# Two-layer transformer trunk with latent and differential attention and gated feed-forward

A Trainium2 kernel in raw Bass, and a series of changes to it. Each change is traced through the code, then its result is given.

SP streams 194 weight units into the two slots of `w_raw`, and Pool splits each into `w_hi` and `w_lo`, so that PE forms each weight product from three matmuls. Attention runs over four head pairs: a prologue, a loop of three `mid` bodies and an `end` body, in which PE, ACT and DVE walk the same list of steps for projection, scores, softmax, transposes and the product with V. PSUM is split by bank, with scores in banks 0 to 3, projections in 4 and 5, transposes in 6 and the head output in 7. Most head outputs go through the single buffer `ost` to `o_dram` and are loaded into `h` for the output product, and the feed-forward part then runs in eleven groups that accumulate into `a`. All order between engines, and between engines and DMAs, comes from counting semaphores whose thresholds are computed from unit, chunk and step numbers.

## The inputs

The reference program's inputs, by name, type and shape:

~~~text
x: float32 [1, 1024, 1024]
g_attn_pre: float32 [2, 1024]
g_attn_post: float32 [2, 1024]
g_ffn_pre: float32 [2, 1024]
g_ffn_post: float32 [2, 1024]
mla_w_down: float32 [1, 1024, 704]
mla_g_q_lat: float32 [1, 384]
mla_w_uq: float32 [1, 384, 1536]
mla_g_kv_lat: float32 [1, 256]
mla_w_ukv: float32 [1, 256, 2048]
mla_w_o: float32 [1, 1024, 1024]
shared_g_kv: float32 [1024]
shared_w_kv: float32 [1024, 2048]
diff_w_q: float32 [1, 1024, 1024]
diff_lambda: float32 [1, 4, 64]
diff_g_subln: float32 [1, 128]
diff_w_o: float32 [1, 1024, 1024]
ffn_w_up: float32 [2, 1024, 5632]
ffn_conv_w: float32 [2, 3, 5632]
ffn_conv_b: float32 [2, 5632]
ffn_w_down: float32 [2, 2816, 1024]
~~~

## The kernel

This version passes the check below. Parts that the changes do not touch are left out, as marked.

~~~python
import math
from contextlib import ExitStack
import concourse.bass as bass
from concourse import mybir
F32 = mybir.dt.float32
F32R = mybir.dt.float32r
BF16 = mybir.dt.bfloat16
ALU = mybir.AluOpType
ACT = mybir.ActivationFunctionType
AX = mybir.AxisListType
P = 128
T = 1024
D = 1024
KT = D // P
HB = 512
HEADS = D // 128
PAIRS = HEADS // 2
DFF = 11 * D // 4
HT = DFF // P
QT = 3 * D // 8 // P
KVT = D // 4 // P
LT = QT + KVT + 1
GROUPS = HT // 2
NJ = T // 256
NORM_EPS = 1e-6
SUBLN_EPS = 1e-5
LAMBDA_INIT = 0.8 - 0.6 * math.exp(-0.3 * 1)
MASKED = -(2.0 ** 100)
MLA_SCALE = (128 + 64) ** -0.5
DIFF_SCALE = 64 ** -0.5
U_LAT = LT
U_MLA = 2 + 4 * (PAIRS - 1) + 2
U_WO = KT
U_FFN = 2 * HT + HT
U_DIFF = 2 + 6 * (PAIRS - 1) + 4
PHASES = [("lat", U_LAT), ("mla", U_MLA), ("wo0", U_WO), ("ffn0", U_FFN),
          ("diff", U_DIFF), ("wo1", U_WO), ("ffn1", U_FFN)]
UNIT0 = {}
UNITS = 0
# ... lines 40 to 42 left out
SMALL = {}
# ... lines 44 to 49 left out
NSMALL = _at
# ... lines 51 to 70 left out
    def take(n):
        while chunks and n > 0:
            c = chunks.pop(0)
            order.append(c)
            n -= c[0] == "C"
# ... lines 76 to 111 left out
def prologue_order(kind):
    if kind == "mla":
        return [("C", 1, "K", 0, ()), ("C", 1, "K", 1, ()), ("C", 1, "Q", 0, ()), ("C", 1, "Q", 1, (0,)),
                ("C", 1, "E", 0, ()), ("C", 1, "E", 1, (1,)), ("R", 1, "E")]
    return [("C", 1, "K", 0, ()), ("C", 1, "K", 1, (0,)), ("R", 1, "K"),
            ("C", 1, "Q", 0, ()), ("C", 1, "Q", 1, (1,)), ("R", 1, "Q")]
# ... lines 118 to 129 left out
def rotated(s):
    return s[-1] is not None and s[0] == "C" and (s[2] == "E" or ROT["kind"] == "diff")
ROT = {"kind": "mla"}
class Body:
    def __init__(self, kind, order):
        ROT["kind"] = kind
        self.steps, self.n = numbered(order)
        self.release = {}
        for s, c in self.steps:
            if s[0] == "C":
                for u in s[4]:
                    self.release[u] = c.get("C", 0) + 1
    def get(self, k):
        return self.n.get(k, 0)
def bodies(kind):
    pro = Body(kind, prologue_order(kind))
    mid = Body(kind, head_order(kind, 0, False) + head_order(kind, 1, False))
    end = Body(kind, head_order(kind, 0, True) + head_order(kind, 1, True))
    return pro, mid, end
MLA_B = bodies("mla")
DIFF_B = bodies("diff")
def total(bs, k):
    return bs[0].get(k) + (PAIRS - 1) * bs[1].get(k) + bs[2].get(k)
def trunk(nc, xT, W, small, conv, lam_in, cos_in, sin_in, consts, outT):
    ctx = ExitStack()
    with ctx:
        SLOT = 4096
        small_cols = 960
        base = nc.sbuf_base
        ctx.enter_context(nc.sbuf_tensor("arena", [P, 51 * 1024 + small_cols], F32))
        base = nc.sbuf_base - (51 * 1024 + small_cols) * 4
        def at(name, slot, n, dt=F32, shape=None):
            return nc.alloc_sbuf_tensor_at(name, shape or [P, n, 1024], dt, offset=base + slot * SLOT)
        w_raw = at("w_raw", 0, 2)
# ... lines 164 to 182 left out
        m["mla"] = dict(
            K=[at("mk0", 12, 2, F32R), at("mk1", 36, 2, F32R)],
            Q=[at("mq0", 14, 2, F32R), at("mq1", 38, 2, F32R)],
            E=at("mqe", 40, 2, F32R), V=at("mv", 22, 4, F32R, [P, 2, KT, 256]),
            PT=at("mpt", 34, 2, F32R), prob=at("mprob", 42, 4), prob1=None,
            raw=at("mraw", 46, 1), t1=at("mt1", 47, 1), sw=at("msw", 48, 1),
            cos=at("mcos", 49, 1), sin=at("msin", 50, 1), ost=at("most", 26, 2, F32R))
        m["diff"] = dict(
            K=[at("dk0", 28, 2, F32R), at("dk1", 30, 2, F32R)],
            Q=[at("dq0", 32, 2, F32R), at("dq1", 34, 2, F32R)],
            V=at("dv", 22, 4, F32R, [P, 2, KT, 256]),
            PT=at("dpt", 26, 2, F32R), prob=at("dprob", 36, 4), prob1=at("dprob1", 40, 2),
# ... lines 195 to 197 left out
        off = [base + 51 * SLOT]
        def tiny(name, cols, dt=F32, width=4):
            t = nc.alloc_sbuf_tensor_at(name, [P, cols], dt, offset=off[0])
            off[0] += (cols * width + 31) // 32 * 32
            return t
        ident = tiny("ident", 128)
        ones = tiny("ones", 128)
        mask_q = tiny("mask_q", 256, BF16, 2)
        mask_k = tiny("mask_k", 256, BF16, 2)
        par = tiny("par", NSMALL)
        cv = tiny("cv", HT * 8)
        nb = tiny("nb", 8)
        sums = tiny("sums", 8)
        rec = tiny("rec", 8)
        lamb = tiny("lamb", 4)
        gate = tiny("gate", 1)
        eps = tiny("eps", 2)
        assert off[0] <= base + 51 * SLOT + small_cols * 4
        cst = at("cst", 22, 1)
        lam_raw = nc.alloc_sbuf_tensor_at("lam_raw", [P, 256], F32, offset=base + 23 * SLOT)
        lam_mul = nc.alloc_sbuf_tensor_at("lam_mul", [P, 128], F32, offset=base + 24 * SLOT)
        ps = ctx.enter_context(nc.psum_tensor("ps", [P, 8 * HB], F32))
        def bank(b, n=1):
            return ps[:, b * HB:(b + n) * HB]
        o_dram = nc.dram_tensor("o_dram", (HEADS, P, 2048), F32, kind="Internal").ap()
        x_dram = nc.dram_tensor("x_dram", (P, KT * T), F32, kind="Internal").ap()
        def sem(name):
            return ctx.enter_context(nc.semaphore(name))
# ... lines 226 to 251 left out
        CH = {"lat": 0}
# ... lines 253 to 256 left out
        KINDS = {"mla": MLA_B, "diff": DIFF_B}
        STORED = {"mla": HEADS - 2, "diff": HEADS - 1}
        X_IN = {1: 32, 2: 32, 3: 48, 4: 48}
        SQ0 = {"wo0": 1, "ffn0": 2 + 2 * KT, "wo1": 3 + 3 * KT, "ffn1": 4 + 5 * KT}
        SS = [1 + 2 * KT, 2 + 3 * KT, 3 + 5 * KT, 4 + 6 * KT]
        ASQ0 = {"wo0": 0, "ffn0": 2 * KT, "wo1": 3 * KT, "ffn1": 5 * KT}
        def slot_of(kind, name, parity):
            if kind == "mla":
                return {"E": 1}.get(name, 1 - parity)
            return {"K": 0, "Q": 1}[name]
        def unit_of(kind, prologue, s):
            name, parity = s[2], s[1]
            if kind == "mla":
                if prologue:
                    return 1 if name == "E" else 0
                return {"V": 0, "E": 3}.get(name, 1 + parity)
            if prologue:
                return 0 if name == "K" else 1
            return {"V": 0, "K": 2 + 2 * parity, "Q": 3 + 2 * parity}[name]
        def counts(kind, body, i):
            pro, mid, _ = KINDS[kind]
            if body is pro:
                return {k: att0(kind, k) for k in "SMTPRCNWA"}
            return {k: att0(kind, k) + pro.get(k) + i * mid.get(k) for k in "SMTPRCNWA"}
        def chunk_bank(kind, body, c):
            pro = KINDS[kind][0]
            return bank(4 + ((0 if body is pro else pro.get("C")) + c) % 2)
        def att0(kind, k):
            return 0 if kind == "mla" else total(MLA_B, k)
        NORM_TILES = [(half, k) for half in range(2) for k in range(KT)]
        def gain(name, k):
            c = SMALL[name] + k
            return par[:, c:c + 1]
        def half_of(t, k, half):
            return t[:, k, half * HB:(half + 1) * HB]
        def products(pe, out, pairs, done):
            n = len(pairs)
            for i, (wh, wl, xh, xl) in enumerate(pairs):
                pe.matmul(out, wh, xh, start=i == 0, stop=False)
                pe.matmul(out, wh, xl, start=False, stop=False)
                last = pe.matmul(out, wl, xh, start=False, stop=i == n - 1)
            last.then_inc(done, 1)
        def blk(slot, b):
            return w_hi[:, slot, b * P:(b + 1) * P], w_lo[:, slot, b * P:(b + 1) * P]
        @block.sync
        def _(sp):
            for s in range(2):
                sp.dma_start(w_raw[:, s, :], W[s, :, :]).then_inc(w_loaded[s], 16)
            with sp.Fori(1, UNITS // 2) as i:
                for s in range(2):
                    sp.wait_ge(w_split, 2 * i + s - 1)
                    sp.dma_start(w_raw[:, s, :], W[bass.ds(2 * i + s, 1), :, :].rearrange("a p n -> p (a n)")
                                 ).then_inc(w_loaded[s], 16)
            for n, (half, k) in enumerate(NORM_TILES):
                sp.wait_ge(x_new, 3 * 16 + n + 1)
                sp.dma_start(outT[:, k, half * HB:(half + 1) * HB], half_of(x, k, half)).then_inc(x_out, 16)
            sp.wait_ge(x_out, 16 * len(NORM_TILES))
        @block.gpsimd
        def _(pool):
            def split(slot, unit, free=None, g=None):
                pool.wait_ge(w_loaded[slot], 8 * (unit - slot) + 16)
                if g is not None:
                    name, width, k0, order_no = g
                    n = 1024 // width
                    v = w_raw[:, slot, :].rearrange("p (k m) -> p k m", k=n)
                    c = SMALL[name] + k0
                    pool.tensor_tensor(v, v, par[:, c:c + n].unsqueeze(2).broadcast_to([P, n, width]),
                                       ALU.mult).then_inc(w_gained, 1)
                    pool.wait_ge(w_gained, order_no + 1)
                if free is not None:
                    pool.wait_ge(free[0], free[1])
                if not isinstance(unit, int):
                    pool.tensor_tensor(gate[:, 0:1], ones[:, 0:1], ones[:, 0:1], ALU.mult)
                pool.tensor_copy(w_hi[:, slot, :], w_raw[:, slot, :]).then_inc(w_hi_done, 1)
                pool.wait_ge(w_hi_done, unit + 1)
                pool.tensor_tensor(w_lo[:, slot, :], w_raw[:, slot, :], w_hi[:, slot, :].bitcast(F32),
                                   ALU.subtract).then_inc(w_split, 1)
            def norm_help(n, first=False, tails=True):
                def add(i, half, k):
                    if first:
                        return
                    pool.wait_ge(a_normed, (n - 1) * 16 + i + 1)
                    pool.tensor_tensor(half_of(x, k, half), half_of(x, k, half), half_of(a, k, half),
                                       ALU.add).then_inc(x_new, 1)
                def tail(i, half, k):
                    pool.wait_ge(h_hi, n * 16 + i + 1)
                    pool.tensor_tensor(half_of(h, 2 * k + 1, half), hf[:, 0, (i % 2) * HB:(i % 2 + 1) * HB],
                                       half_of(h, 2 * k, half).bitcast(F32), ALU.subtract).then_inc(h_lo, 1)
                if not first:
                    pool.wait_ge(x_in, X_IN[n])
                for k in range(KT):
                    add(k, 0, k)
# ... lines 349 to 355 left out
            def pairs_free(ch, q):
                return [(proj_done, ch + 4 * q + 3), (proj_done, ch + 4 * q + 4)]
            def attention(kind, before, norm=None):
                u0, ch = UNIT0[kind], CH[kind]
                pro, mid, end = KINDS[kind]
                gained = [0]
                def g(body_unit, part):
# ... lines 363 to 369 left out
                    return (name, 256 if sort[0] == "V" else 128, KT // 2 if sort == "Vb" else 0)
                def one(slot, unit, free, gg):
                    split(slot, unit, free, None if gg is None else gg + (unit - u0,))
                for u in range(2):
# ... lines 374 to 378 left out
                def body(i, b, n_units, skip):
                    cb = c1 + i * mid.get("C")
                    for u in range(skip, n_units):
                        if u >= 2:
                            free = (proj_done, cb + b.release[u - 2])
                        else:
                            free = (proj_done, cb - mid.get("C") + mid.release[nu - 2 + u])
                        one(u % 2, u0 + 2 + i * nu + u, free, g(u, "mid"))
# ... lines 387 to 394 left out
            def out_product(name, before):
                u0, ch = UNIT0[name], CH[name]
                for u in range(2):
                    split(u, u0 + u, before[u])
                with pool.Fori(1, KT // 2) as q:
                    free = pairs_free(ch, q - 1)
                    for u in range(2):
                        split(u, u0 + 2 * q + u, free[u])
                return pairs_free(ch, KT // 2 - 1)
            def ffn(layer, before):
                u0, up0, dn0 = UNIT0[f"ffn{layer}"], 4 * HT * layer, 8 * GROUPS * layer
                for u in range(2):
                    split(u, u0 + u, before[u])
                norm_help(2 * layer + 1)
                pool.memset(a[:, :, :], 0.0).then_inc(acc_zero, 1)
                for u in range(2):
                    split(u, u0 + 2 + u, (up_done, up0 + 3 + u))
                def group(i):
                    ui = u0 + 4 + 6 * (i - 1)
                    up, dn = up0 + 8 * i, dn0 + 8 * (i - 1)
                    split(0, ui, (up_done, up))
                    split(1, ui + 1, (up_done, up) if isinstance(i, int) else (dn_done, dn))
                    split(0, ui + 2, (up_done, up + 3))
                    split(1, ui + 3, (up_done, up + 4))
                    split(0, ui + 4, (dn_done, dn + 4))
                    split(1, ui + 5, (up_done, up + 7))
                group(1)
                with pool.Fori(2, GROUPS) as i:
                    group(i)
                split(0, u0 + U_FFN - 2, (up_done, up0 + 8 * GROUPS))
                split(1, u0 + U_FFN - 1, (dn_done, dn0 + 8 * (GROUPS - 1)))
                return [(dn_done, dn0 + 8 * GROUPS - 4), (dn_done, dn0 + 8 * GROUPS)]
            pool.memset(ones[:, :], 1.0).then_inc(consts_ready, 1)
            for u in range(2):
                split(u, u)
            norm_help(0, first=True)
            with pool.Fori(1, LT // 2) as q:
                free = pairs_free(0, q - 1)
# ... lines 433 to 436 left out
            before = ffn(0, before)
            pool.wait_ge(par_in, 16)
            before = attention("diff", before, norm=2)
            before = out_product("wo1", before)
# ... lines 441 to 443 left out
        def _(pe):
            def x_stats(n, first=False):
                for i, (half, k) in enumerate(NORM_TILES):
                    pe.wait_ge(x_sq, n * 16 + i + 1)
                    pe.matmul(bank(6 + half), ones[:, :], sq[:, 0, (i % 2) * HB:(i % 2 + 1) * HB],
                              start=k == 0, stop=k == KT - 1).then_inc(x_stat, 1)
            def a_stats(n):
                pe.wait_ge(ss_add, SS[n])
                for half in range(2):
                    pe.matmul(bank(4 + half), ones[:, :], half_of(ss, 0, half), start=True, stop=True
                              ).then_inc(a_stat, 1)
            def wait_h(n, half, k):
                pe.wait_ge(h_lo, n * 16 + half * KT + k + 1)
            def pair_of_units(unit, ch, first_bank_use, norm):
                for half in range(2):
                    for u in range(2):
                        if half == 0:
                            pe.wait_ge(w_split, unit + u + 1)
                        if not first_bank_use:
                            pe.wait_ge(proj_out, ch + 2 * half + u - 3)
# ... lines 464 to 484 left out
            def attention(kind):
                b = m[kind]
                pro, mid, end = KINDS[kind]
                mla = kind == "mla"
                def chunk(s, out, prologue, ch, unit):
                    _, parity, name, part, _ = s
                    pe.wait_ge(proj_out, ch - 1)
                    if name == "V":
                        for tt in range(2):
# ... lines 494 to 496 left out
                            if mla:
                                pe.wait_ge(w_split, unit + 1)
                                for k in range(KVT):
                                    w = slice(k * 256, (k + 1) * 256)
# ... lines 501 to 513 left out
                        return
                    pe.wait_ge(w_split, unit + 1)
                    slot = slot_of(kind, name, parity)
                    if mla:
# ... lines 518 to 527 left out
                def steps(body, i):
# ... lines 529 to 531 left out
                    for s, c in body.steps:
# ... lines 533 to 536 left out
                        elif s[0] == "S":
                            _, parity, j, q, comp = s
                            L = 256 * (j + 1)
# ... lines 540 to 548 left out
                            for lo in range(0, L, HB):
# ... lines 550 to 552 left out
                                Q, K = b["Q"][parity], b["K"][parity]
                                if mla:
                                    terms = [(Q[:, 0, qc], K[:, 0, kc]), (Q[:, 0, qc], K[:, 1, kc]),
                                             (Q[:, 1, qc], K[:, 0, kc])]
                                    E = b["E"]
# ... lines 558 to 580 left out
                                    last = pe.transpose(bank(6)[:, (2 * e + q) * P:(2 * e + q + 1) * P],
                                                        b["prob"][:, (2 * j + q) % 4, k * P:(k + 1) * P],
                                                        ident[:, :])
                            last.then_inc(t_done, 1)
                        elif s[0] == "P":
                            _, parity, j, g = s
                            if j == 0 and parity == 0:
                                pe.wait_ge(proj_out, ch + 4)
                            pe.wait_ge(t_lo, n0["P"] + cc["P"] + 1)
                            if g == 0 and (j, parity) != (0, 0):
                                pe.wait_ge(o_lo if mla else o_copied, 2 * NJ * i + NJ * parity + j)
                            r = cc["P"] % 2
                            V = b["V"]
                            vc = slice(parity * P, (parity + 1) * P)
                            out = bank(7)[:, 0:256]
                            for e in range(2):
                                k = 2 * g + e
                                pc = slice(r * HB + e * 256, r * HB + (e + 1) * 256)
                                ph, pl = b["PT"][:, 0, pc], b["PT"][:, 1, pc]
# ... lines 600 to 612 left out
                steps(end, PAIRS - 1)
            def out_product(layer):
                name = f"wo{layer}"
                pe.wait_ge(o_loaded, 16 * (layer + 1))
                pe.wait_ge(o_lo, 2 * NJ * PAIRS * (layer + 1))
                pe.wait_ge(proj_out, CH[name])
                pair_of_units(UNIT0[name], CH[name], True, None)
                with pe.Fori(1, KT // 2) as q:
                    pair_of_units(UNIT0[name] + 2 * q, CH[name] + 4 * q, False, None)
            def ffn(layer):
                u0, up0, dn0 = UNIT0[f"ffn{layer}"], 4 * HT * layer, 8 * GROUPS * layer
                c0, h0 = 2 * HT * layer, HT * layer
                def up(n, unit, slots, wait):
                    for half in range(2):
                        for u in range(2):
                            if half == 0:
                                pe.wait_ge(w_split, unit + u + 1)
                                if wait:
                                    pe.wait_ge(conv_done, c0 + 2 * n - 1 + u)
                            for k in range(KT):
                                wait_h(2 * layer + 1, half, k)
                                wh, wl = blk(slots[u], k)
                                xh, xl = half_of(h, 2 * k, half), half_of(h, 2 * k + 1, half)
                                out = bank(2 * u + half)
                                pe.matmul(out, wh, xh, start=k == 0, stop=False)
                                pe.matmul(out, wh, xl, start=False, stop=False)
                                last = pe.matmul(out, wl, xh, start=False, stop=k == KT - 1)
                            last.then_inc(up_done, 1)
                def down(g, par_, part, unit, slot):
                    pe.wait_ge(w_split, unit + 1)
                    pe.wait_ge(hid_lo, h0 + 2 * g + 2)
                    for f4 in range(4):
                        f = 4 * part + f4
                        if f >= 2:
                            pe.wait_ge(acc_done, dn0 + 8 * g + f - 1)
                        for half in range(2):
                            out = bank(4 + 2 * (f % 2) + half)
                            for k in range(2):
                                wh, wl = blk(slot, 2 * f4 + k)
                                t = 4 * par_ + 2 * k
                                xh, xl = half_of(hid, t, half), half_of(hid, t + 1, half)
                                pe.matmul(out, wh, xh, start=k == 0, stop=False)
                                pe.matmul(out, wh, xl, start=False, stop=False)
                                last = pe.matmul(out, wl, xh, start=False, stop=k == 1)
                        last.then_inc(dn_done, 1)
                def group(i, odd):
                    ui = u0 + 4 + 6 * (i - 1)
                    up(2 * i, ui, (0, 1), True)
                    if not (isinstance(i, int) and i == 1):
                        down_wait(i)
                    down(i - 1, 1 - odd, 0, ui + 2, 0)
                    up(2 * i + 1, ui + 3, (1, 0), True)
                    down(i - 1, 1 - odd, 1, ui + 5, 1)
                def down_wait(i):
                    pe.wait_ge(acc_done, dn0 + 8 * (i - 1))
                up(0, u0, (0, 1), False)
                up(1, u0 + 2, (0, 1), True)
                group(1, 1)
                group(2, 0)
                with pe.Fori(1, (GROUPS - 1) // 2) as mm:
                    group(2 * mm + 1, 1)
                    group(2 * mm + 2, 0)
                down_wait(GROUPS)
                down(GROUPS - 1, 0, 0, u0 + U_FFN - 2, 0)
                down(GROUPS - 1, 0, 1, u0 + U_FFN - 1, 1)
            pe.wait_ge(consts_ready, 1)
            pe.wait_ge(consts_in, 16)
            pe.wait_ge(mask_ready, 2)
            x_stats(0, True)
# ... lines 682 to 697 left out
        def _(act):
            def rstd(dst, src, n, which, ln_sem, ln_n, done):
                act.activation(dst, src, ACT.Ln, bias=eps[:, which:which + 1], scale=1.0 / n).then_inc(ln_sem, 1)
                act.wait_ge(ln_sem, ln_n)
                return act.activation(dst, dst, ACT.Exp, scale=-0.5).then_inc(done, 1)
# ... lines 703 to 712 left out
                def head(i, half, k):
                    act.wait_ge(h_f, n * 16 + i + 1)
                    act.activation(half_of(h, 2 * k, half), hf[:, 0, (i % 2) * HB:(i % 2 + 1) * HB], ACT.Copy
                                   ).then_inc(h_hi, 1)
                def r(half):
                    act.wait_ge(x_stat, n * 16 + (half + 1) * KT)
                    rstd(half_of(rstd_x, 0, half), bank(6 + half), D, 0, x_ln, 2 * n + half + 1, x_rstd)
# ... lines 720 to 728 left out
            def a_norm(n):
                for half in range(2):
                    act.wait_ge(a_stat, 2 * n + half + 1)
                    rstd(half_of(rstd_a, 0, half), bank(4 + half), D, 0, a_ln, 2 * n + half + 1, a_rstd)
# ... lines 733 to 751 left out
            def swap(dst, src, k, done):
                for r in range(4):
                    act.dma_start(dst[32 * r:32 * r + 32, 0, :], src[32 * (r ^ 1):32 * (r ^ 1) + 32, k, :]
                                  ).then_inc(done, 16)
            def attention(kind):
# ... lines 757 to 759 left out
                nth = 0 if mla else 1
                def steps(body, i, first=0, stop=None):
                    n0 = counts(kind, body, i)
                    ch = CH[kind] - att0(kind, "C") + n0["C"]
                    o0 = 2 * NJ * PAIRS * nth
                    for s, c in body.steps[first:stop]:
# ... lines 766 to 796 left out
                        elif s[0] == "S":
# ... lines 798 to 802 left out
                            act.activation(dst, ps[:, 2 * (t % 2) * HB:2 * (t % 2) * HB + L], ACT.Exp,
                                           bias=nb[:, t % 8:t % 8 + 1],
                                           accum_out=sums[:, 2 * e + comp:2 * e + comp + 1]).then_inc(sc_exp, 1)
                        elif s[0] == "T":
                            r = cc["T"] % 2
                            act.wait_ge(t_done, n0["T"] + cc["T"] + 1)
                            act.activation(b["PT"][:, 0, r * HB:(r + 1) * HB], bank(6), ACT.Copy).then_inc(t_hi, 1)
                        elif s[0] == "P":
                            _, parity, j, g = s
                            if g == j:
# ... lines 813 to 815 left out
                                else:
                                    act.activation(b["o32"][:, 0, (j % 2) * 256:(j % 2) * 256 + 256],
                                                   bank(7)[:, 0:256], ACT.Copy).then_inc(o_copied, 1)
                                    act.wait_ge(o_copied, 2 * NJ * i + NJ * parity + j + 1)
                                    act.activation(b["osq"][:, 0, (j % 2) * 256:(j % 2) * 256 + 256],
                                                   b["o32"][:, 0, (j % 2) * 256:(j % 2) * 256 + 256], ACT.Square
# ... lines 822 to 827 left out
                            act.wait_ge(proj_out, n + 1)
                            store_head(body, i, parity, j, b["o32"][:, 0, (j % 2) * 256:(j % 2) * 256 + 256], o0)
                def store_head(body, i, parity, j, src, o0):
                    hh = 2 * i + parity
                    cols = slice(j * 256, (j + 1) * 256)
                    if body is end and (mla or parity == 1):
                        act.activation(h[:, 2 * hh, cols], src, ACT.Copy).then_inc(o_hi, 1)
                        return
                    if j == 0:
                        act.wait_ge(o_stored, 16 * (1 + hh + (STORED["mla"] if nth else 0)))
                    act.activation(b["ost"][:, 0, cols], src, ACT.Copy).then_inc(o_hi, 1)
                    if j == NJ - 1:
                        act.wait_ge(o_lo, o0 + NJ * (hh + 1))
                        act.dma_start(o_dram[bass.ds(hh, 1) if not isinstance(hh, int) else slice(hh, hh + 1), :, :]
                                      .rearrange("a p n -> p (a n)"),
                                      b["ost"][:, :, :].bitcast(F32).rearrange("p t n -> p (t n)")).then_inc(o_stored, 16)
                steps(pro, 0)
                with act.Fori(0, PAIRS - 1) as i:
                    steps(mid, i)
                ne = STORED[kind]
                cut = next(k for k, (s, c) in enumerate(end.steps) if s[:3] == ("M", 1, 1))
                steps(end, PAIRS - 1, 0, cut)
                act.wait_ge(o_stored, 16 * (1 + ne + (STORED["mla"] if nth else 0)))
                act.wait_ge(sc_done, att0(kind, "S") + (PAIRS - 1) * mid.get("S") + end.get("S") // 2 + 1)
                act.dma_start(h[:, 0:2 * ne, :].bitcast(F32).rearrange("p (a t) n -> p a (t n)", t=2),
                              o_dram[0:ne, :, :].rearrange("a p n -> p a n")).then_inc(o_loaded, 16)
                steps(end, PAIRS - 1, cut, len(end.steps))
            def out_squares(layer):
                ch, c0 = CH[f"wo{layer}"], SQ0[f"wo{layer}"]
                def pair(q):
                    for n in range(4):
                        half, u = n // 2, n % 2
# ... lines 860 to 866 left out
                with act.Fori(1, KT // 2) as q:
                    pair(q)
            def ffn(layer):
                up0, c0, h0 = 4 * HT * layer, 2 * HT * layer, HT * layer
                def tile(n, tp, hp, k):
                    for v in range(2):
                        act.wait_ge(up_done, up0 + 4 * n + 3 + v)
                        w = cv[:, bass.ds(8 * n + 4 * v + 2, 1)]
                        bi = cv[:, bass.ds(8 * n + 4 * v + 3, 1)]
# ... lines 876 to 880 left out
                    act.activation(hid[:, 4 * hp + 2 * k, :], tg[:, 2 * tp, :], ACT.Copy).then_inc(hid_hi, 1)
                act.wait_ge(conv_in, 16 * (layer + 1))
                tile(0, 0, 0, 0)
                tile(1, 1, 0, 1)
# ... lines 885 to 894 left out
            act.dma_start(x[:, :, :].rearrange("p k n -> p (k n)"), xT).then_inc(x_in, 16)
            act.dma_start(par[:, :], small).then_inc(par_in, 16)
            act.dma_start(ident[:, :], consts[:, 0:128]).then_inc(consts_in, 16)
            act.dma_start(cst[:, 0, 0:512], consts[:, 128:640]).then_inc(mask_in, 16)
            act.dma_start(lam_raw[:, :], lam_in).then_inc(lam_loaded, 16)
            act.dma_start(cv[:, :], conv[0, :, :]).then_inc(conv_in, 16)
            b = m["mla"]
            act.dma_start(b["cos"][:, 0, :], cos_in).then_inc(table_in, 16)
            act.dma_start(b["sin"][:, 0, :], sin_in).then_inc(table_in, 16)
            act.nop().then_inc(o_stored, 16)
            act.wait_ge(eps_set, 2)
            act.wait_ge(lam_step, 2)
            act.activation(lamb[:, 2:4], lamb[:, 0:2], ACT.Exp).then_inc(lam_exp, 1)
            x_norm(0, first=True)
            latents()
            attention("mla")
            act.wait_ge(pv_done, total(MLA_B, "P"))
            act.wait_ge(o_lo, 2 * NJ * PAIRS)
            act.dma_start(x[:, :, :].rearrange("p k n -> p (k n)"), xT).then_inc(x_in, 16)
            out_squares(0)
# ... lines 915 to 926 left out
            act.wait_ge(pv_done, total(MLA_B, "P") + total(DIFF_B, "P"))
            act.wait_ge(o_lo, 2 * 2 * NJ * PAIRS)
            act.dma_start(x[:, :, :].rearrange("p k n -> p (k n)"), x_dram).then_inc(x_in, 16)
            out_squares(1)
# ... lines 931 to 935 left out
        def _(dve):
            def x_norm(n, post=None, pre=None, heads=True):
                def old(i, half, k):
                    if k == 0:
                        dve.wait_ge(a_rstd, 2 * (n - 1) + half + 1)
                    dve.scalar_tensor_tensor(half_of(a, k, half), half_of(a, k, half), gain(post, k),
                                             half_of(rstd_a, 0, half), ALU.mult, ALU.mult).then_inc(a_normed, 1)
                def new(i, half, k):
                    if k == 0:
# ... lines 945 to 951 left out
                    else:
                        dve.scalar_tensor_tensor(dst, half_of(x, k, half), gain(pre, k), half_of(rstd_x, 0, half),
                                                 ALU.mult, ALU.mult).then_inc(h_f, 1)
                if post is not None:
                    for k in range(KT):
# ... lines 957 to 966 left out
                def copies(q):
                    for n in range(4):
                        half, u = n // 2, n % 2
                        dve.wait_ge(proj_done, 4 * q + n + 1)
                        dve.tensor_copy(lat[:, bass.ds(2 * q + u, 1), half * HB:(half + 1) * HB]
                                        .rearrange("p a n -> p (a n)"), bank(2 * half + u)).then_inc(proj_out, 1)
# ... lines 973 to 993 left out
            def latent_tail(t):
                dve.wait_ge(l_hi, t + 1)
                c, k = (cq, t) if t < QT else (ckv, t - QT)
                dve.tensor_tensor(c[:, 2 * k + 1, :], lat[:, t, :], c[:, 2 * k, :].bitcast(F32), ALU.subtract
                                  ).then_inc(l_lo, 1)
            def attention(kind):
# ... lines 1000 to 1003 left out
                o0 = 2 * NJ * PAIRS * nth
                dve.wait_ge(table_in, 32 * (nth + 1))
                def tail(dst, src, hi, done, scale=1.0):
                    if scale == 1.0:
                        dve.tensor_tensor(dst, src, hi.bitcast(F32), ALU.subtract).then_inc(done, 1)
                    else:
                        dve.scalar_tensor_tensor(dst, src, scale, hi.bitcast(F32), ALU.mult, ALU.subtract
                                                 ).then_inc(done, 1)
                def store_tail(body, i, parity, j, src):
                    hh = 2 * i + parity
                    cols = slice(j * 256, (j + 1) * 256)
                    dve.wait_ge(o_hi, o0 + NJ * hh + j + 1)
                    dst = h[:, 2 * hh:2 * hh + 2, cols] if body is end and (mla or parity == 1) else b["ost"][:, :, cols]
                    tail(dst[:, 1, :], src, dst[:, 0, :], o_lo)
                def steps(body, i):
                    n0 = counts(kind, body, i)
                    ch = CH[kind] - att0(kind, "C") + n0["C"]
                    for s, c in body.steps:
# ... lines 1022 to 1025 left out
                        if s[0] == "C":
# ... lines 1027 to 1032 left out
                            elif name == "E" or not mla:
                                dve.wait_ge(r_lo, n0["R"] + cc["R"])
                                dve.tensor_tensor(half_of(b["t1"], 0, part), src, half_of(b["cos"], 0, part),
                                                  ALU.mult).then_inc(proj_out, 1)
                            else:
                                d = b[name][1 - parity]
# ... lines 1039 to 1058 left out
                            dve.wait_ge(sc_done, n0["S"] + t + 1)
                            dve.tensor_reduce(nb[:, t % 8:t % 8 + 1], ps[:, 2 * (t % 2) * HB:2 * (t % 2) * HB + L],
                                              AX.X, ALU.max, negate=True).then_inc(sc_max, 1)
                        elif s[0] == "M":
                            _, parity, j, q = s
                            e, L, mm = (2 * j + q) % 4, 256 * (j + 1), n0["M"] + cc["M"]
                            per = NJ * 2 * (1 if mla else 2)
                            dve.wait_ge(sc_exp, n0["S"] + per * parity + (2 * j + q + 1) * (1 if mla else 2))
                            w = 1 if mla else 2
                            dve.reciprocal(rec[:, 2 * e:2 * e + w], sums[:, 2 * e:2 * e + w]).then_inc(m_rec, 1)
                            dve.wait_ge(m_rec, mm + 1)
                            if mla:
                                dve.tensor_scalar(b["prob"][:, e, 0:L], b["prob"][:, e, 0:L], rec[:, 2 * e:2 * e + 1], None,
                                                  ALU.mult).then_inc(m_done, 1)
                            else:
                                dve.tensor_scalar(b["prob1"][:, q, 0:L], b["prob1"][:, q, 0:L], rec[:, 2 * e + 1:2 * e + 2],
                                                  lamb[:, 0:1], ALU.mult, ALU.mult).then_inc(m_one, 1)
                                dve.wait_ge(m_one, mm - att0("diff", "M") + 1)
                                dve.scalar_tensor_tensor(b["prob"][:, e, 0:L], b["prob"][:, e, 0:L], rec[:, 2 * e:2 * e + 1],
                                                         b["prob1"][:, q, 0:L], ALU.mult, ALU.add
                                                         ).then_inc(m_done, 1)
                        elif s[0] == "T":
                            r = cc["T"] % 2
                            dve.wait_ge(t_hi, n0["T"] + cc["T"] + 1)
                            rc = slice(r * HB, (r + 1) * HB)
                            tail(b["PT"][:, 1, rc], bank(6), b["PT"][:, 0, rc], t_lo)
                        elif s[0] == "P" and mla:
                            _, parity, j, g = s
# ... lines 1087 to 1093 left out
                            dve.scalar_tensor_tensor(o, o, lamb[:, 1:2], r, ALU.mult, ALU.mult
                                                     ).then_inc(proj_out, 1)
                            store_tail(body, i, parity, j, o)
                steps(pro, 0)
                with dve.Fori(0, PAIRS - 1) as i:
                    steps(mid, i)
                steps(end, PAIRS - 1)
            def out_product(layer):
                ch, c0, q0 = CH[f"wo{layer}"], SQ0[f"wo{layer}"], ASQ0[f"wo{layer}"]
                dve.wait_ge(o_lo, 2 * NJ * PAIRS * (layer + 1))
                dve.memset(ss[:, :, :], 0.0).then_inc(ss_add, 1)
                dve.wait_ge(ss_add, c0)
                with dve.Fori(0, KT // 2) as q:
                    for n in range(4):
                        half, u = n // 2, n % 2
                        dve.wait_ge(proj_done, ch + 4 * q + n + 1)
                        dve.tensor_copy(a[:, bass.ds(2 * q + u, 1), half * HB:(half + 1) * HB]
                                        .rearrange("p a n -> p (a n)"), bank(2 * half + u)).then_inc(proj_out, 1)
                        dve.wait_ge(a_sq, q0 + 4 * q + n + 1)
                        dve.wait_ge(ss_add, c0 + 4 * q + n)
                        dve.tensor_tensor(half_of(ss, 0, half), half_of(ss, 0, half), sq[:, 1, u * HB:(u + 1) * HB],
                                          ALU.add).then_inc(ss_add, 1)
            def ffn(layer):
                c0, h0, d0 = 2 * HT * layer, HT * layer, 8 * GROUPS * layer
                def conv_tile(n, tp):
# ... lines 1119 to 1128 left out
                def product(n, tp):
                    dve.wait_ge(silu_done, h0 + n + 1)
                    dve.wait_ge(conv_done, c0 + 2 * n + 2)
                    dve.tensor_tensor(tg[:, 2 * tp, :], tg[:, 2 * tp, :], tg[:, 2 * tp + 1, :], ALU.mult
                                      ).then_inc(hid_f, 1)
                def hid_tail(n, tp, hp, k):
                    dve.wait_ge(hid_hi, h0 + n + 1)
                    dve.tensor_tensor(hid[:, 4 * hp + 2 * k + 1, :], tg[:, 2 * tp, :],
                                      hid[:, 4 * hp + 2 * k, :].bitcast(F32), ALU.subtract).then_inc(hid_lo, 1)
                def add(g, f):
                    dve.wait_ge(dn_done, d0 + 8 * g + f + 1)
                    dve.tensor_tensor(a[:, f, :], a[:, f, :], bank(4 + 2 * (f % 2), 2), ALU.add).then_inc(acc_done, 1)
                conv_tile(0, 0)
# ... lines 1142 to 1145 left out
                hid_tail(1, 1, 0, 1)
                dve.wait_ge(acc_zero, layer + 1)
                with dve.Fori(0, (GROUPS - 1) // 2) as mm:
                    for g in range(2):
# ... lines 1150 to 1172 left out
            for r in range(2):
                dve.tensor_tensor(lam_mul[:, 64 * r:64 * r + 64], lam_raw[:, 128 * r:128 * r + 64],
                                  lam_raw[:, 128 * r + 64:128 * r + 128], ALU.mult).then_inc(lam_mul_done, 1)
            dve.wait_ge(lam_mul_done, 2)
            for r in range(2):
# ... lines 1178 to 1197 left out
_INS = ["x", "W", "small", "conv", "lam", "cos", "sin", "consts"]
def kernel(**inputs):
# ... lines 1200 to 1204 left out
    def tiles(w):
        k, n = w.shape
        return w.reshape(k // P, P, n // P, P).transpose(0, 2, 1, 3)
    W = np.zeros((UNITS, P, 1024), f)
    at = [0]
    def unit(blocks):
        c = 0
        for b in blocks:
            W[at[0], :, c:c + b.shape[1]] = b
            c += b.shape[1]
        at[0] += 1
    def whole(w):
        t = tiles(w)
        for mt in range(t.shape[1]):
            unit([t[k, mt] for k in range(t.shape[0])])
# ... lines 1220 to 1223 left out
    def mla_qk(n):
        unit([uq[k, :, n, 0:128] for k in range(QT)] + [ukv[k, :, n, 0:128] for k in range(KVT)])
    def mla_rope(p):
        unit([uq[k, :, 2 * p:2 * p + 2, 128:192].reshape(P, 128) for k in range(QT)])
# ... lines 1228 to 1238 left out
        def gate_value(n):
            for v in range(2):
                unit([up[k, n + HT * v] for k in range(KT)])
        def part(g, half):
            unit([dn[2 * g + k, 4 * half + m_] for m_ in range(4) for k in range(2)])
# ... lines 1244 to 1254 left out
    def diff_qk(n):
        unit([kv[k, :, n * P:(n + 1) * P] for k in range(KT)])
        unit([wq[k, :, n * P:(n + 1) * P] for k in range(KT)])
# ... lines 1258 to 1267 left out
    def cols(v):
        return v.reshape(-1, P).T
# ... lines 1270 to 1291 left out
    for name, v in zip(_INS, (xT, W, small, conv, lam, cos, sin, consts)):
        v = np.ascontiguousarray(v, dtype=f)
        arrays["in_" + name] = v
        args.append(nc.dram_tensor("in_" + name, v.shape, F32, kind="ExternalInput").ap())
    out = nc.dram_tensor("out_x", (P, KT, T), F32, kind="ExternalOutput").ap()
# ... lines 1297 to 1301 left out
~~~

## The check

Each version is built for the chip and then run in the instruction-level simulator with its race detector on. The run must end, and the outputs must be finite and agree with the reference within bounds. A version can fail by a data race (a PSUM bank conflict among them), a semaphore race, a deadlock, NaN or inf, wrong values, a read of memory that it has not written, or a refusal by the build. The simulator fills memory that was never written with NaN and refuses most reads of bytes that still belong to an earlier tile.

## Change 1, to the kernel above

~~~diff
--- before.py
+++ after.py
@@ -587,7 +587,7 @@
                             if j == 0 and parity == 0:
                                 pe.wait_ge(proj_out, ch + 4)
                             pe.wait_ge(t_lo, n0["P"] + cc["P"] + 1)
-                            if g == 0 and (j, parity) != (0, 0):
+                            if g == 0:
                                 pe.wait_ge(o_lo if mla else o_copied, 2 * NJ * i + NJ * parity + j)
                             r = cc["P"] % 2
                             V = b["V"]
@@ -658,8 +658,7 @@
                 def group(i, odd):
                     ui = u0 + 4 + 6 * (i - 1)
                     up(2 * i, ui, (0, 1), True)
-                    if not (isinstance(i, int) and i == 1):
-                        down_wait(i)
+                    down_wait(i)
                     down(i - 1, 1 - odd, 0, ui + 2, 0)
                     up(2 * i + 1, ui + 3, (1, 0), True)
                     down(i - 1, 1 - odd, 1, ui + 5, 1)
~~~

The PE now waits on `o_lo` or `o_copied` at every P step with `g == 0`, the first of a pair included, and `group` calls `down_wait` for every group, the first included. Two things are to be checked: whether `2 * NJ * i` on `o_lo` or `o_copied` is reached without work queued behind that P step, and whether `acc_done` reaches `dn0` before group 1 in both layers.

`2 * NJ * i` is 8 times the pair index. Each earlier pair has run two heads of `NJ` = 4 column blocks, and every block adds one to `o_lo` in `store_tail` (mla) or one to `o_copied` with ACT's Copy out of `bank(7)` (diff). The prologue holds only C and R steps. PE, ACT and DVE walk the same `body.steps`, so the 8 * i increments belong to P steps listed before the waiting one and need no matmul that is still to be issued. At `i = 0` the threshold is 0; in `end` it is 24, from three `mid` bodies.

`dn0` is 88 * `layer`. In layer 0, `down_wait(1)` asks for 0. In layer 1 it asks for 88. There `down_wait(2)` asks for 96 when only the 8 adds of group 0 of that layer can exist, so 88 is what layer 0 leaves behind: 8 values of `f` in 11 groups. Those adds wait in `add` for `dn_done` values that layer 0's own `down` calls supply. Both new waits are met by earlier work.

Verdict: it passes the check.

Result: the version passed the check.

## Change 2, on top of change 1

~~~diff
--- before.py
+++ after.py
@@ -587,7 +587,7 @@
                             if j == 0 and parity == 0:
                                 pe.wait_ge(proj_out, ch + 4)
                             pe.wait_ge(t_lo, n0["P"] + cc["P"] + 1)
-                            if g == 0:
+                            if g == 0 and (j, parity) != (0, 0):
                                 pe.wait_ge(o_lo if mla else o_copied, 2 * NJ * i + NJ * parity + j)
                             r = cc["P"] % 2
                             V = b["V"]
@@ -833,7 +833,7 @@
                         act.activation(h[:, 2 * hh, cols], src, ACT.Copy).then_inc(o_hi, 1)
                         return
                     if j == 0:
-                        act.wait_ge(o_stored, 16 * (1 + hh + (STORED["mla"] if nth else 0)))
+                        act.wait_ge(o_stored, 16 * (hh + (STORED["mla"] if nth else 0)))
                     act.activation(b["ost"][:, 0, cols], src, ACT.Copy).then_inc(o_hi, 1)
                     if j == NJ - 1:
                         act.wait_ge(o_lo, o0 + NJ * (hh + 1))
~~~

The PE's P-step wait again skips the first step of each pair, and the `o_stored` threshold in `store_head` drops by 16 while the `nop` increment stays. Two things are to be checked: whether the previous head's DMA out of `ost` has landed before `store_head` rewrites `ost`, and whether `bank(7)` is drained before the first P step of the next pair without the `o_lo` or `o_copied` wait.

One `ost` buffer serves every stored head of a kind. ACT and DVE fill it for head `hh`, and ACT then issues the `dma_start` from `ost` to `o_dram`, which adds 16 to `o_stored`. `act.nop().then_inc(o_stored, 16)` has added 16 before any head. At head 1 with `j == 0` the threshold is now 16 * 1 = 16, which the `nop` alone supplies, while head 0's store takes the count from 16 to 32. The Trainium skill, page "DMA: Bandwidth & Descriptors", states that only the full completion increment shows that a transfer is over. The `o_lo` wait stands before the DMA and says nothing about its end. The Copy into `b["ost"][:, 0, cols]` for head 1 is thus unordered against head 0's transfer, which reads the same bytes.

`bank(7)` is covered. The first P step of a pair still waits on `t_lo`, added by a T step that DVE runs behind the previous pair's last `store_tail`. In diff, ACT's `t_hi` Copy stands behind its Copy out of `bank(7)`. The fault is the rewrite of `ost`, met in mla at head 1.

Verdict: it fails with a data race.

Result: the version failed with a data race.

~~~text
RaceCondition: Single-core race (core 0)
WRITE(most_81) without proper synchronization with prior op READ(most_81) that updates o_stored to 32, but this WRITE only waited on o_stored >= 0. The prior op is SDMA packets on HWDGE queue of Activation (qActDynamicHW) engines 0,1,2,3,4,5,6,7,8,9,10,11,12,13,14,15 (#16 on engine 0).
Prior Instruction I-9585 : ACT DMACopy out=[dt.float32@o_dram_set:R[Activation_tmp_9583][[2048, 128], [1, 2048]], R64[Activation_bcreg1_lo:Activation_bcreg1_hi]] in=[dt.float32@most_81_set:[[2048, 128], [1, 2048]], R64[Activation_bcreg1_lo:Activation_bcreg1_hi]] queue=qActDynamicHW mode=Copy oob_is_err=True cce_op=AluOpType.bypass single_packet=False ant_dge_precooked=True  update:S[o_stored]+=16
[cut]
~~~

## Change 3, on top of change 1

~~~diff
--- before.py
+++ after.py
@@ -409,18 +409,15 @@
                 pool.memset(a[:, :, :], 0.0).then_inc(acc_zero, 1)
                 for u in range(2):
                     split(u, u0 + 2 + u, (up_done, up0 + 3 + u))
-                def group(i):
+                with pool.Fori(1, GROUPS) as i:
                     ui = u0 + 4 + 6 * (i - 1)
                     up, dn = up0 + 8 * i, dn0 + 8 * (i - 1)
                     split(0, ui, (up_done, up))
-                    split(1, ui + 1, (up_done, up) if isinstance(i, int) else (dn_done, dn))
+                    split(1, ui + 1, (dn_done, dn))
                     split(0, ui + 2, (up_done, up + 3))
                     split(1, ui + 3, (up_done, up + 4))
                     split(0, ui + 4, (dn_done, dn + 4))
                     split(1, ui + 5, (up_done, up + 7))
-                group(1)
-                with pool.Fori(2, GROUPS) as i:
-                    group(i)
                 split(0, u0 + U_FFN - 2, (up_done, up0 + 8 * GROUPS))
                 split(1, u0 + U_FFN - 1, (dn_done, dn0 + 8 * (GROUPS - 1)))
                 return [(dn_done, dn0 + 8 * GROUPS - 4), (dn_done, dn0 + 8 * GROUPS)]
@@ -833,7 +830,7 @@
                         act.activation(h[:, 2 * hh, cols], src, ACT.Copy).then_inc(o_hi, 1)
                         return
                     if j == 0:
-                        act.wait_ge(o_stored, 16 * (1 + hh + (STORED["mla"] if nth else 0)))
+                        act.wait_ge(o_stored, 16 * (hh + (STORED["mla"] if nth else 0)))
                     act.activation(b["ost"][:, 0, cols], src, ACT.Copy).then_inc(o_hi, 1)
                     if j == NJ - 1:
                         act.wait_ge(o_lo, o0 + NJ * (hh + 1))
@@ -846,7 +843,7 @@
                 ne = STORED[kind]
                 cut = next(k for k, (s, c) in enumerate(end.steps) if s[:3] == ("M", 1, 1))
                 steps(end, PAIRS - 1, 0, cut)
-                act.wait_ge(o_stored, 16 * (1 + ne + (STORED["mla"] if nth else 0)))
+                act.wait_ge(o_stored, 16 * (ne + (STORED["mla"] if nth else 0)))
                 act.wait_ge(sc_done, att0(kind, "S") + (PAIRS - 1) * mid.get("S") + end.get("S") // 2 + 1)
                 act.dma_start(h[:, 0:2 * ne, :].bitcast(F32).rearrange("p (a t) n -> p a (t n)", t=2),
                               o_dram[0:ne, :, :].rearrange("a p n -> p a n")).then_inc(o_loaded, 16)
@@ -900,7 +897,6 @@
             b = m["mla"]
             act.dma_start(b["cos"][:, 0, :], cos_in).then_inc(table_in, 16)
             act.dma_start(b["sin"][:, 0, :], sin_in).then_inc(table_in, 16)
-            act.nop().then_inc(o_stored, 16)
             act.wait_ge(eps_set, 2)
             act.wait_ge(lam_step, 2)
             act.activation(lamb[:, 2:4], lamb[:, 0:2], ACT.Exp).then_inc(lam_exp, 1)
~~~

Pool's first `ffn` group is folded into the loop with a `dn_done` wait for slot 1, and the initial `o_stored` increment is removed with 16 taken off both its thresholds. Two things are to be checked: whether at `i = 1` slot 1 of `w_hi` and `w_lo` is rewritten only after `up` has finished reading it, and whether each `o_stored` threshold equals 16 times the stores that must have landed.

At `i = 1`, `dn` equals `dn0`, which is 0 in layer 0 and, in layer 1, the 88 that layer 0 has already given. Slot 1 then holds unit `u0 + 3`, read by `up(1, u0 + 2, (0, 1), True)` with `u = 1`. Each `up` adds 4 to `up_done`, in this call the last one after slot 1's final product, so those reads are over at `up0 + 8`; the Trainium skill, page "TensorE: Matmul & The Clock Gate", has matmuls complete in program order. Just before, `split(0, ui, (up_done, up))` holds Pool for exactly `up0 + 8`, and slot 1's copies stand behind that wait. Trips 1 to 10 cover units `u0 + 4` to `u0 + 63`.

Without the `nop`, `o_stored` counts stores alone. Head `hh` of mla waits for 16 * `hh`, the stores of all heads before it, and the load waits for 16 * 6 = 96. Diff continues from six: head `hh` waits for 16 * (6 + `hh`), and the load for 16 * 13 = 208, which is 6 + 7 stores. No head waits for its own store.

Verdict: it passes the check.

Result: the version passed the check.

## Change 4, to the kernel above

~~~diff
--- before.py
+++ after.py
@@ -847,7 +847,7 @@
                 ne = STORED[kind]
                 cut = next(k for k, (s, c) in enumerate(end.steps) if s[:3] == ("M", 1, 1))
                 steps(end, PAIRS - 1, 0, cut)
-                act.wait_ge(o_stored, 16 * (1 + ne + (STORED["mla"] if nth else 0)))
+                act.wait_ge(o_stored, 16 * (ne + (STORED["mla"] if nth else 0)))
                 act.wait_ge(sc_done, att0(kind, "S") + (PAIRS - 1) * mid.get("S") + end.get("S") // 2 + 1)
                 act.dma_start(h[:, 0:2 * ne, :].bitcast(F32).rearrange("p (a t) n -> p a (t n)", t=2),
                               o_dram[0:ne, :, :].rearrange("a p n -> p a n")).then_inc(o_loaded, 16)
~~~

The `o_stored` threshold before the load of `o_dram` into `h` drops by 16, while the initial `nop` increment and the thresholds in `store_head` stay. Two things are to be checked: whether all `ne` stores to `o_dram` have landed when that load is issued, with the `nop` increment counted in `o_stored`, and whether another wait orders the last store before the load in both attention kinds.

The `nop` adds 16 to `o_stored`, and every stored head adds 16 when its DMA lands. In mla `ne` is 6, so the six stores bring the count to 16 * 7 = 112. The load now waits for 16 * 6 = 96, which is the `nop` and five stores. `store_head` for head 5 has already waited for 16 * (1 + 5) = 96 at `j == 0`, before its own store was issued. The load's wait therefore adds nothing that covers head 5. Diff has the same gap: 208 is the `nop` and twelve stores, while thirteen are needed.

The other wait in front of the load is on `sc_done`, which counts PE's score steps and tells nothing about the DMA of head 5's store. In `end`, mla's `store_head` returns before its `o_stored` wait. Both transfers are issued by ACT, but the Trainium skill, page "DMA: Bandwidth & Descriptors", says that one queue does not order a DMA's reads behind an earlier DMA's writes. The mla load thus reads head 5's rows of `o_dram` with no order against the store that writes them.

Verdict: it fails with a data race.

Result: the version failed with a data race.

~~~text
RaceCondition: Single-core race (core 0)
READ(o_dram) without proper synchronization with prior op WRITE(o_dram) that updates o_stored to 112, but this READ only waited on o_stored >= 96. Both are SDMA packets (numbered per (queue, engine) ring, over the whole run, in the order their producers registered them): prior is packets on HWDGE queue of Activation (qActDynamicHW) engines 0,1,2,3,4,5,6,7,8,9,10,11,12,13,14,15 (#33 on engine 0); current is packets on HWDGE queue of Activation (qActDynamicHW) engines 0,1,2,3,4,5,6,7,8,9,10,11,12,13,14,15 (#34 on engine 0): same ring (engine 0), but no packet from #33 up to (not including) #34 c [cut]
[cut]
~~~

## Change 5, on top of change 3

~~~diff
--- before.py
+++ after.py
@@ -208,9 +208,8 @@
         cv = tiny("cv", HT * 8)
         nb = tiny("nb", 8)
         sums = tiny("sums", 8)
-        rec = tiny("rec", 8)
+        rec = tiny("rec", 2)
         lamb = tiny("lamb", 4)
-        gate = tiny("gate", 1)
         eps = tiny("eps", 2)
         assert off[0] <= base + 51 * SLOT + small_cols * 4
         cst = at("cst", 22, 1)
@@ -310,11 +309,17 @@
             for n, (half, k) in enumerate(NORM_TILES):
                 sp.wait_ge(x_new, 3 * 16 + n + 1)
                 sp.dma_start(outT[:, k, half * HB:(half + 1) * HB], half_of(x, k, half)).then_inc(x_out, 16)
-            sp.wait_ge(x_out, 16 * len(NORM_TILES))
+            sp.wait_ge(x_out, 16 * 17)
         @block.gpsimd
         def _(pool):
             def split(slot, unit, free=None, g=None):
-                pool.wait_ge(w_loaded[slot], 8 * (unit - slot) + 16)
+                loads = 8 * (unit - slot) + 16
+                if not isinstance(unit, int):
+                    loads = pool.snap(loads)
+                    if free is not None and not isinstance(free[1], int):
+                        free = (free[0], pool.snap(free[1]))
+                pool.wait_ge(consts_ready, 1)
+                pool.wait_ge(w_loaded[slot], loads)
                 if g is not None:
                     name, width, k0, order_no = g
                     n = 1024 // width
@@ -325,8 +330,6 @@
                     pool.wait_ge(w_gained, order_no + 1)
                 if free is not None:
                     pool.wait_ge(free[0], free[1])
-                if not isinstance(unit, int):
-                    pool.tensor_tensor(gate[:, 0:1], ones[:, 0:1], ones[:, 0:1], ALU.mult)
                 pool.tensor_copy(w_hi[:, slot, :], w_raw[:, slot, :]).then_inc(w_hi_done, 1)
                 pool.wait_ge(w_hi_done, unit + 1)
                 pool.tensor_tensor(w_lo[:, slot, :], w_raw[:, slot, :], w_hi[:, slot, :].bitcast(F32),
@@ -663,9 +666,7 @@
                     pe.wait_ge(acc_done, dn0 + 8 * (i - 1))
                 up(0, u0, (0, 1), False)
                 up(1, u0 + 2, (0, 1), True)
-                group(1, 1)
-                group(2, 0)
-                with pe.Fori(1, (GROUPS - 1) // 2) as mm:
+                with pe.Fori(0, (GROUPS - 1) // 2) as mm:
                     group(2 * mm + 1, 1)
                     group(2 * mm + 2, 0)
                 down_wait(GROUPS)
@@ -1060,16 +1061,16 @@
                             per = NJ * 2 * (1 if mla else 2)
                             dve.wait_ge(sc_exp, n0["S"] + per * parity + (2 * j + q + 1) * (1 if mla else 2))
                             w = 1 if mla else 2
-                            dve.reciprocal(rec[:, 2 * e:2 * e + w], sums[:, 2 * e:2 * e + w]).then_inc(m_rec, 1)
+                            dve.reciprocal(rec[:, 0:w], sums[:, 2 * e:2 * e + w]).then_inc(m_rec, 1)
                             dve.wait_ge(m_rec, mm + 1)
                             if mla:
-                                dve.tensor_scalar(b["prob"][:, e, 0:L], b["prob"][:, e, 0:L], rec[:, 2 * e:2 * e + 1], None,
+                                dve.tensor_scalar(b["prob"][:, e, 0:L], b["prob"][:, e, 0:L], rec[:, 0:1], None,
                                                   ALU.mult).then_inc(m_done, 1)
                             else:
-                                dve.tensor_scalar(b["prob1"][:, q, 0:L], b["prob1"][:, q, 0:L], rec[:, 2 * e + 1:2 * e + 2],
+                                dve.tensor_scalar(b["prob1"][:, q, 0:L], b["prob1"][:, q, 0:L], rec[:, 1:2],
                                                   lamb[:, 0:1], ALU.mult, ALU.mult).then_inc(m_one, 1)
                                 dve.wait_ge(m_one, mm - att0("diff", "M") + 1)
-                                dve.scalar_tensor_tensor(b["prob"][:, e, 0:L], b["prob"][:, e, 0:L], rec[:, 2 * e:2 * e + 1],
+                                dve.scalar_tensor_tensor(b["prob"][:, e, 0:L], b["prob"][:, e, 0:L], rec[:, 0:1],
                                                          b["prob1"][:, q, 0:L], ALU.mult, ALU.add
                                                          ).then_inc(m_done, 1)
                         elif s[0] == "T":
@@ -1095,7 +1096,6 @@
                 steps(end, PAIRS - 1)
             def out_product(layer):
                 ch, c0, q0 = CH[f"wo{layer}"], SQ0[f"wo{layer}"], ASQ0[f"wo{layer}"]
-                dve.wait_ge(o_lo, 2 * NJ * PAIRS * (layer + 1))
                 dve.memset(ss[:, :, :], 0.0).then_inc(ss_add, 1)
                 dve.wait_ge(ss_add, c0)
                 with dve.Fori(0, KT // 2) as q:
~~~

`rec` shrinks to two columns, `gate` gives way to snapped thresholds and a `consts_ready` wait, the final `x_out` threshold rises, the PE's `ffn` loop absorbs two groups, and the vector `out_product` loses its `o_lo` wait. Two things are to be checked: whether every read of `rec` precedes the next `reciprocal` into it, and whether `tensor_copy` into `w_hi` still follows both the `w_loaded` and `free` waits.

Every M step now writes `rec[:, 0:w]`. In mla the step waits on `sc_exp`, runs `reciprocal` into `rec[:, 0:1]`, waits on `m_rec`, and runs `tensor_scalar` with `rec[:, 0:1]` as its scale, adding to `m_done`. The next step's `reciprocal` writes the same column behind a wait on `sc_exp` alone, which ACT's exponentials raise. The `m_rec` wait covers the earlier `reciprocal`, not its reader, and the M step has no wait on `m_done`. In the version it starts from, `e = (2 * j + q) % 4` kept neighbouring steps in different columns. Here the step for `q = 1` overwrites the scale of `q = 0`. The queue is strict FIFO, so the reader starts first; what is missing is a wait or an explicit drain on DVE that shows that it has finished, which the check demands.

In `split`, `tensor_copy` into `w_hi` still stands behind the `w_loaded` wait and then the `free` wait; removing `gate` moves neither.

A second fault is `16 * 17` = 272 on `x_out`, against 16 stores worth 256. That wait is SP's last line, so the race in the first attention is met before it.

Verdict: it fails with a data race.

Result: the version failed with a data race.

~~~text
RaceCondition: Single-core race (core 0)
WRITE(rec_106) without proper synchronization with prior op READ(rec_106) which is DVE instruction #68, but this WRITE is only synchronized with DVE instructions through #67.
Prior Instruction I-10135 : DVE TensorScalarPtr wait:S[m_rec]>=R[DVE_tmp_10114] out=[dt.float32@mprob_75_set:[[4096, 128], [1, 256]]] in=[dt.float32@mprob_75_set:[[4096, 128], [1, 256]], dt.float32@rec_106_set:[[2, 128], [1, 1]]] op0=AluOpType.mult reverse0=False op1=AluOpType.bypass reverse1=False apply_transpose=False is_tensor_scalar_addr=False is_scalar_tensor_tensor=False is_tensor_tensor_scan=False negate_second_output=False  update:S[m_done]++1
[cut]
~~~
